# A change to a kernel

A Trainium2 kernel in Tile for eight cores. Each change is traced through the code before it is run; then its result is given, and at the end why.

## The inputs

From the reference program:

~~~python
D_MODEL = 1024
BATCH = 1
SEQ = 512
DEPTH = 2
CTX_LEN = 256
GRID_W = 64
HEAD_DIM = 64
N_HEADS_A = (D_MODEL // 2) // HEAD_DIM
N_KV_A = N_HEADS_A // 4
GQA_GROUP = N_HEADS_A // N_KV_A
WINDOW = 128
BLOCK = 128
BAND = BLOCK + 2 * WINDOW
CONV_CH = D_MODEL // 4
CONV_W = 3
DIFF_DIM = 32
N_HEADS_C = (D_MODEL // 4) // (2 * DIFF_DIM)
N_EXPERTS = 16
EXPERT_FF = D_MODEL
CAPACITY_FACTOR = 2
ROPE_THETA = 10000.0
EPS = 1e-6
NEG_INF = -1e30
A_Q = N_HEADS_A * HEAD_DIM
A_KV = N_KV_A * HEAD_DIM
C_QK = N_HEADS_C * 2 * DIFF_DIM
C_V = N_HEADS_C * 2 * DIFF_DIM
PROJ_SPLITS = (A_Q, A_KV, A_KV, CONV_CH, CONV_CH, CONV_CH, C_QK, C_QK, C_V)
PROJ_DIM = A_Q + 2 * A_KV + 3 * CONV_CH + 2 * C_QK + C_V
MIX_DIM = A_Q + CONV_CH + C_V
kernel_name = 'hybrid_parallel_heads_ec_moe_dit'
_drawn_inputs = setup_float32
def setup_float32(seed: int = 0) -> dict:
    key = jax.random.key(0)
    ks = jax.random.split(key, 20)
    D = D_MODEL
    f32 = jnp.float32
    def nrm(k, shape, s):
        return jax.random.normal(k, shape, f32) * s
    return {
        'x': nrm(ks[0], (BATCH, SEQ, D), 1.0),
        'c': nrm(ks[1], (BATCH, D), 1.0),
        'ctx': nrm(ks[2], (BATCH, CTX_LEN, D), 1.0),
        'c_ctx': nrm(ks[3], (D,), 1.0),
        'w_ada': nrm(ks[4], (DEPTH, D, 6 * D), 0.5 * D ** -0.5),
        'b_ada': nrm(ks[5], (DEPTH, 6 * D), 0.02),
        'norm1': 1.0 + nrm(ks[6], (DEPTH, D), 0.02),
        'norm2': 1.0 + nrm(ks[7], (DEPTH, D), 0.02),
        'w_in': nrm(ks[8], (DEPTH, D, PROJ_DIM), D ** -0.5),
        'w_out': nrm(ks[9], (DEPTH, MIX_DIM, D), MIX_DIM ** -0.5),
        'attn_sink': nrm(ks[10], (DEPTH, N_HEADS_A), 0.5),
        'conv_w': nrm(ks[11], (DEPTH, CONV_W, CONV_CH), CONV_W ** -0.5),
        'diff_lambda': nrm(ks[12], (DEPTH, 4, DIFF_DIM), 0.1),
        'diff_subln': 1.0 + nrm(ks[13], (DEPTH, 2 * DIFF_DIM), 0.02),
        'router': nrm(ks[14], (DEPTH, D, N_EXPERTS), D ** -0.5),
        'w_gate': nrm(ks[15], (DEPTH, N_EXPERTS, D, EXPERT_FF), D ** -0.5),
        'w_up': nrm(ks[16], (DEPTH, N_EXPERTS, D, EXPERT_FF), D ** -0.5),
        'w_down': nrm(ks[17], (DEPTH, N_EXPERTS, EXPERT_FF, D), EXPERT_FF ** -0.5),
        'norm_final': 1.0 + nrm(ks[18], (D,), 0.02),
    }
def setup_float32(seed=0):
    import zlib
    import numpy as np
    out = dict(_drawn_inputs(seed))
    spreads = {}
    factors = {'norm1': 5.367,
     'norm2': 6.235,
     'attn_sink': 8.0,
     'diff_subln': 190.915,
     'norm_final': 23.819,
     'diff_lambda': 2.739}
    for name, (base, spread) in spreads.items():
        noise = np.random.default_rng([zlib.crc32(name.encode()), seed]).standard_normal(out[name].shape)
        drawn = base * np.exp(spread * noise) if base else spread * noise
        out[name] = __import__('jax').numpy.asarray(drawn.astype(out[name].dtype))
    for name, factor in factors.items():
        out[name] = (out[name] * factor).astype(out[name].dtype)
    return out
def setup_inputs():
    return {k: jnp.asarray(v).astype(jnp.bfloat16) for k, v in setup_float32(0).items()}
~~~

## The kernel

This version passes the check below. Parts that the changes do not touch are left out, as marked.

~~~python
import math
from contextlib import ExitStack
import ml_dtypes
import numpy as np
import concourse.bass as bass
import concourse.tile as tile
from concourse import mybir
F32 = mybir.dt.float32
BF = mybir.dt.bfloat16
I32 = mybir.dt.int32
ALU = mybir.AluOpType
ACT = mybir.ActivationFunctionType
AX = mybir.AxisListType
G8 = [list(range(8))]
EPS = 1e-6
NEG = -1e30
AXES = ("core_a", "core_b", "hbm")
NPBF = ml_dtypes.bfloat16
DEPTH = 3
def input_shard_spec():
    return {
        "x": (None, AXES, None),
        "ctx": (None, AXES, None),
        "w_ada": (None, None, AXES),
        "b_ada": (None, AXES),
        "w_gate": (None, AXES, None, None),
        "w_up": (None, AXES, None, None),
        "w_down": (None, AXES, None, None),
    }
def _angles(n):
    inv = 10000.0 ** (-np.arange(0, n, 2, dtype=np.float32) / np.float32(n))
    t = np.arange(512)
    row = (t // 64).astype(np.float32)
    col = (t % 64).astype(np.float32)
    return row[:, None] * inv[None, :], col[:, None] * inv[None, :]
def _rope_tables(d):
# ... lines 37 to 45 left out
    swap = np.zeros((d, d), np.float32)
# ... lines 47 to 51 left out
    return np.tile(cos, (rep, 1)), np.tile(sin, (rep, 1)), np.kron(np.eye(rep, dtype=np.float32), swap)
def _constants():
# ... lines 54 to 65 left out
    iota = np.tile(np.arange(64, dtype=np.float32), (128, 1))
# ... lines 67 to 72 left out
    i2c = np.zeros((128, 64), np.float32)
# ... lines 74 to 81 left out
    selc = np.zeros((128, 14, 128), np.float32)
# ... lines 83 to 94 left out
    for be in range(12):
# ... lines 96 to 102 left out
        selc=selc.reshape(128, 14 * 128).astype(NPBF),
        sel36=sel36.astype(NPBF),
    )
def kernel(tc, ins, outs):
# ... lines 107 to 111 left out
    V, A, PE, mm = nc.vector, nc.scalar, nc.tensor, nc.tensor.matmul
    def bc(ap, shape):
        return ap.to_broadcast(shape)
    with ExitStack() as es:
        es.enter_context(tc.manual_schedule(engines={mybir.EngineType.SP}))
        wp = es.enter_context(tc.sbuf_pool(name="wp", bufs=1))
        sp = es.enter_context(tc.sbuf_pool(name="sp", bufs=1))
        st = es.enter_context(tc.sbuf_pool(name="st", bufs=1))
        psum = {"n": 0, "wide": False}
        def psum_layout(wide):
            if "stack" in psum:
                psum["stack"].close()
            psum["stack"] = ExitStack()
            psum["pool"] = psum["stack"].enter_context(tc.psum_pool(name=f"pp{psum['n']}", bufs=1))
            psum["n"] += 1
            psum["wide"] = wide
        psum_layout(False)
        es.callback(lambda: psum["stack"].close())
        def ps(name, dt=F32):
            return psum["pool"].tile(
                [128, 1024 if dt == F32 else 2048], dt, name=name, tag="ps", bufs=3 if psum["wide"] else 2
            )
        def pb(name, dt=F32):
            if psum["wide"] and name == "warm":
                return ps(name, dt)
            second = name.startswith("po") or name in ("psqA1", "psqx1", "psc", "plg", "pb2")
            tag, bufs = (("po" if second else "pt"), 1) if psum["wide"] else ("pb", 4)
            return psum["pool"].tile([128, 512 if dt == F32 else 1024], dt, name=name, tag=tag, bufs=bufs)
        def allgather(name, dst, src, pattern, kind="repeat", sizes=None):
            sizes = sizes or ({"a": 16} if "(b a)" in pattern else None)
            with tc.collective(replica_groups=G8, shared_outs=[dst], sems=1, stream=name) as cc:
                (s,) = cc.sems
                inc = cc.remote_dma_broadcast_einops(dst, src, remote_sem=s, **{kind: pattern}, sizes=sizes)
                return cc.wait_inc(s, inc, acquire=[dst])
        def pe_order():
            return tc.manual_schedule(engines={mybir.EngineType.PE})
        def warm(cnt, src=None):
            w = pb("warm")
            for _ in range(cnt):
                mm(w[:, 0:512], ident, trib[:] if src is None else src, start=True, stop=True)
        def nosync(later, earlier, why):
            tc.add_manual_dep(
                later.ins, earlier.ins.name,
                mybir.DependencyInfo(mybir.DependencyClass.NoSync, mybir.DependencyReason.DATA),
                reason=why,
            )
        def after(later, earlier, why):
            tc.add_manual_dep(
                later.ins, earlier.ins.name,
                mybir.DependencyInfo(mybir.DependencyClass.Sync, mybir.DependencyReason.DATA),
                reason=why,
            )
        chain, gates = [], {}
        def wload(o, i):
            d = nc.sync.dma_start(out=o, in_=i)
            if len(chain) >= DEPTH:
                after(d, chain[-DEPTH], "bounded weight stream")
            chain.append(d)
            return d
        def wt(name):
            return wp.tile([128, 4096], BF, name=name, tag="w", bufs=13)
# ... lines 173 to 185 left out
        def load_win(l, between=None):
            wi = ins["w_in"][l].rearrange("(k p) n -> p k n", p=128)
            def tl(nm):
                return wt(f"win{l}{nm}")[:].rearrange("p (k n) -> p k n", k=8)
            t = tl("kk")
# ... lines 191 to 243 left out
        bfc = sp.tile([128, 396], BF, name="bfc")
        nc.sync.dma_start(out=bfc[:], in_=cst["bfc"][:, :])
        ident, ones, i2, i2c, nkb = bfc[:, 0:128], bfc[:, 128:256], bfc[:, 256:320], bfc[:, 320:384], bfc[:, 384:396]
        crow = sp.tile([16, 128], BF, name="crow")
        nc.sync.dma_start(out=crow[0:8, :], in_=ins["c"][0].rearrange("(k p) -> k p", p=128))
        nc.sync.dma_start(out=crow[8:16, :], in_=ins["c_ctx"].rearrange("(k p) -> k p", p=128))
        brow = sp.tile([12, 128], BF, name="brow")
        nc.sync.dma_start(out=brow[:], in_=ins["b_ada"].rearrange("l (k p) -> (l k) p", p=128))
        xin = st.tile([96, 1024], BF, name="xin", tag="ht")
        nc.scalar.dma_start(out=xin[0:64, :], in_=ins["x"][0, :, :])
        nc.scalar.dma_start(out=xin[64:96, :], in_=ins["ctx"][0, :, :])
        LN, EXP = "natural_log_exp_and_others", "exp_and_others"
        A.preload_act_table_set(LN)
        ada = load_ada(0)
        vrow = sp.tile([54, 128], BF, name="vrow")
# ... lines 259 to 267 left out
        sinkb = sp.tile([128, 16], BF, name="sinkb")
        lamb = sp.tile([128, 256], BF, name="lamb")
        nc.gpsimd.dma_start(out=sinkb[:], in_=ins["attn_sink"].rearrange("l h -> (l h)").partition_broadcast(128))
        nc.gpsimd.dma_start(out=lamb[:], in_=ins["diff_lambda"].rearrange("l a d -> (l a d)").partition_broadcast(128))
        epsb = sp.tile([128, 1], F32, name="epsb")
        V.memset(epsb[:], EPS)
        f32c = sp.tile([128, 384 + 64 + 96], F32, name="f32c")
        swA, swC, bd = (f32c[:, i * 128:(i + 1) * 128] for i in range(3))
        iota, ind = f32c[:, 384:448], f32c[0:2, 448:544]
        selc = sp.tile([128, 14, 128], BF, name="selc")
        sel36 = sp.tile([36, 12], BF, name="sel36")
        rope = sp.tile([128, 4, 64], F32, name="rope")
        maskt = sp.tile([128, 512], BF, name="maskt")
        trib = sp.tile([128, 512], BF, name="trib")
        rout = sp.tile([128, 2, 8, 16], BF, name="rout")
        def load_consts():
            wload(f32c[:], cst["f32c"][:, :])
            wload(
                rope[:].rearrange("p a c -> p (a c)"),
                cst["rope"][bass.ds(pid, 1), :, :].rearrange("o p f -> (o p) f"),
            )
        def load_selc():
            wload(selc[:].rearrange("p a b -> p (a b)"), cst["selc"][:, :])
# ... lines 291 to 306 left out
        def rsqrt(v, n, scale, np_=128):
            y = st.tile([128, n], F32, name="rsy", tag="rsy", bufs=2)
            t = st.tile([128, n], F32, name="rst", tag="rst", bufs=2)
            ln = A.activation(t[0:np_], v, ACT.Ln, bias=epsb[0:np_], scale=scale)
            if table:
                nosync(ln, table[-1], "table")
            A.activation(y[0:np_], t[0:np_], ACT.Exp, scale=-0.5)
            return y[0:np_]
        HALVES, PARTS = ((0, 4), (4, 8)), ((0, 5), (5, 8))
        def square(sq, n, a, b):
            A.activation(sq[:, a:b, 0:n], xT[:, a:b, 0:n], ACT.Square)
        def new_sq():
            return st.tile([128, 8, 96], BF, name="sq", tag="sq")
        def stat(sq, n):
            pss = pb("pss")
            for k in range(8):
                mm(pss[:, 0:n], ones, sq[:, k, 0:n], start=(k == 0), stop=(k == 7))
            return rsqrt(pss[:, 0:n], n, 1.0 / 1024)
        def stat_rows(sq, n):
            pss = pb("psr")
            for k in range(8):
                mm(pss[0:n, 0:1], sq[:, k, 0:n], ones[:, 0:1], start=(k == 0), stop=(k == 7))
            return rms_rows(pss, n)
        def rms_rows(pss, n):
            return rsqrt(pss[0:n, 0:1], 1, 1.0 / 1024, n)
        def scale_feat(dst, src, a_, n, k0, k1, op=ALU.mult):
            for a, b, s in [s for s in segs_all if s[0] < n]:
                V.tensor_tensor(
                    dst[:, k0:k1, a:b], src[:, :, a:b], bc(a_[:, k0:k1, s:s + 1], [128, k1 - k0, b - a]), op
                )
        def new_split():
            return st.tile([128, 8, 96], BF, name="hh", tag="hh"), st.tile([128, 8, 96], BF, name="hl", tag="hl")
        def split(hh, hl, h, n, a, b):
            A.activation(hh[:, a:b, 0:n], h[:, a:b, 0:n], ACT.Copy)
            V.tensor_tensor(hl[:, a:b, 0:n], h[:, a:b, 0:n], hh[:, a:b, 0:n], ALU.subtract)
        def by_r(dst, src, r, a, b):
            V.tensor_tensor(dst[:, a:b], src[:, a:b], bc(r.unsqueeze(1), [128, b - a, 96]), ALU.mult)
        def norm_mod(md, first, sq):
# ... lines 345 to 347 left out
            else:
                h = st.tile([128, 8, 96], F32, name="h", tag="h")
# ... lines 350 to 361 left out
        def modulation_mm(l, ada):
            pm = pb(f"pm{l}")
            for k in range(8):
                for t in range(6):
                    mm(
                        pm[:, t * 4:t * 4 + 4], ada[k // 4][:, k % 4, t * 128:(t + 1) * 128],
                        sT[:, k].rearrange("p z s -> p (z s)"), start=(k == 0 and t == 0), stop=(k == 7 and t == 5),
                    )
            return pm
        def modulation(l, pm, between=None):
            pmv = pm[:, 0:24].rearrange("p (t z s) -> p t z s", z=2, s=2)
            mo = sp.tile([128, 6, 2], F32, name=f"mo{l}")
            V.tensor_tensor(mo[:], pmv[:, :, 0], bc(bT[:, l].unsqueeze(2), [128, 6, 2]), ALU.add)
            V.tensor_tensor(mo[:], mo[:], pmv[:, :, 1], ALU.add)
            md = sp.tile([128, 8, 12], F32, name=f"md{l}")
# ... lines 377 to 383 left out
            for i, nt in ((1, n1T), (4, n2T)):
                a = sp.tile([128, 8, 2], F32, name=f"modA{l}{i}")
# ... lines 386 to 392 left out
        def router_bias(l, md):
            bh = sp.tile([128, 2, 8, 2], BF, name=f"bh{l}")
            V.tensor_copy(bh[:, 0], md["B2"])
            V.tensor_tensor(bh[:, 1], md["B2"], bh[:, 0], ALU.subtract)
            p1 = pb("pb1")
            for k in range(8):
                for z in range(2):
                    mm(p1[0:2, 0:16], bh[:, z, k, :], rout[:, l, k, :], start=(k + z == 0), stop=(k + z == 8))
            bw = sp.tile([2, 16], F32, name=f"bw{l}")
            V.tensor_copy(bw[:], p1[0:2, 0:16])
            p2 = pb("pb2")
            mm(p2[0:96, 0:16], ind, bw[:], start=True, stop=True)
            lb = sp.tile([96, 16], F32, name=f"lb{l}")
            V.tensor_copy(lb[:], p2[0:96, 0:16])
            md["lb"] = lb
        with tc.manual_schedule(
            engines={mybir.EngineType.PE, mybir.EngineType.DVE, mybir.EngineType.Activation}
        ):
            xT = sp.tile([128, 8, 96], F32, name="xT")
# ... lines 412 to 420 left out
            cT = sp.tile([128, 16], F32, name="cT")
            V.tensor_copy(cT[:], pc0[:, 0:16])
            sg = sp.tile([128, 16], F32, name="sg")
# ... lines 424 to 427 left out
            sT = sp.tile([128, 8, 2, 2], BF, name="sT")
# ... lines 429 to 431 left out
            h0 = st.tile([128, 8, 96], F32, name="h", tag="h")
# ... lines 433 to 436 left out
            bT_ = sp.tile([128, 12], F32, name="bT")
# ... lines 438 to 442 left out
            vT = sp.tile([128, 54], F32, name="vT")
# ... lines 444 to 450 left out
        sinkx = sp.tile([128, 2, 4], BF, name="sinkx")
        sinkc = sp.tile([128, 2], BF, name="sinkc")
        rowf = sp.tile([128, 2], F32, name="rowf")
        rowfc = sp.tile([128, 1], F32, name="rowfc")
        def small_rows():
            skv = sinkb[:].rearrange("p (l i h) -> p l i h", l=2, h=2)
            V.tensor_copy(sinkx[0:64], skv[0:64, :, :, 0])
            V.tensor_copy(sinkx[64:128], skv[64:128, :, :, 1])
            skc = sinkb[:, 0:8].rearrange("p (g h) -> p g h", g=2)
            for i in range(4):
                V.tensor_copy(sinkc[32 * i:32 * i + 32], skc[32 * i:32 * i + 32, :, i])
            lm = sp.tile([128, 2, 2, 32], F32, name="lm")
            lbv = lamb[:].rearrange("p (l a b d) -> p l a b d", l=2, a=2, b=2)
            lams = sp.tile([128, 2, 2], F32, name="lams")
            for l in range(2):
                V.tensor_tensor(lm[:, l], lbv[:, l, :, 0, :], lbv[:, l, :, 1, :], ALU.mult)
            V.tensor_reduce(lams[:], lm[:], AX.X, ALU.add)
            A.activation(lams[:], lams[:], ACT.Exp)
            for l in range(2):
                li = 0.8 - 0.6 * math.exp(-0.3 * l)
                V.memset(rowf[0:64, l:l + 1], 1.0)
                V.tensor_tensor(rowf[64:128, l:l + 1], lams[64:128, l, 1:2], lams[64:128, l, 0:1], ALU.subtract)
                V.tensor_scalar(rowf[64:128, l:l + 1], rowf[64:128, l:l + 1], -li, None, ALU.add)
                if l == 0:
                    for i in range(4):
                        s = slice(32 * i, 32 * i + 32)
                        if i % 2 == 0:
                            V.memset(rowfc[s], 1.0)
                        else:
                            V.tensor_tensor(rowfc[s], lams[s, 0, 1:2], lams[s, 0, 0:1], ALU.subtract)
                            V.tensor_scalar(rowfc[s], rowfc[s], -li, None, ALU.add)
        hal = sp.tile([128, 10, 8], F32, name="hal")
        V.memset(hal[:], 0.0)
        SA, SC = 64 ** -0.5, 32 ** -0.5
        def layer(l, md, win, wout, moe, mid, sq1):
# ... lines 486 to 492 left out
            def proj(o, w, nt=96):
                for k in range(8):
                    mm(o[:, 0:nt], w[:, k], hh[:, k, 0:nt], start=(k == 0), stop=False)
                    mm(o[:, 0:nt], w[:, k], hl[:, k, 0:nt], start=False, stop=(k == 7))
            def rotate(x, pr, groups):
                rt = st.tile([128, 6, 64], F32, name="rt", tag="rt")
                pv = pr[:, 0:384].rearrange("p (a b) -> p a b", b=64)
                for a, b, c in groups:
                    V.tensor_tensor(rt[:, a:b], pv[:, a:b], bc(rope[:, c + 1:c + 2], [128, b - a, 64]), ALU.mult)
                    V.tensor_tensor(x[:, a:b, 0:64], x[:, a:b, 0:64], bc(rope[:, c:c + 1], [128, b - a, 64]), ALU.mult)
                a, b = groups[0][0], groups[-1][1]
                V.tensor_tensor(x[:, a:b, 0:64], x[:, a:b, 0:64], rt[:, a:b], ALU.add)
            def swap(pr, x, groups):
                for a, b, c in groups:
                    mm(pr[:, a * 64:b * 64], swC if c else swA, x[:, a:b, 0:64], start=True, stop=True)
            def halves_out(dst, src, w):
                A.activation(dst[:, 0:w], src[:, 0:w], ACT.Copy)
                V.tensor_copy(dst[:, w:2 * w], src[:, w:2 * w])
# ... lines 511 to 513 left out
            kf = st.tile([128, 3, 96], F32, name="kf", tag="kf")
            A.activation(kf[:].rearrange("p a b -> p (a b)"), pk[:, 0:288], ACT.Copy)
            pq = ps("pq")
            qf = st.tile([128, 6, 96], F32, name="qf", tag="ht")
# ... lines 518 to 531 left out
            k2 = st.tile([128, 2, 3, 96], BF, name="k2", tag="k2")
# ... lines 533 to 544 left out
            ks = st.tile([128, 6, 96], BF, name="ks", tag="ks")
            A.activation(ks[:, 0:3].rearrange("p a b -> p (a b)"), pks[0][:, 0:288], ACT.Copy)
            ks_done = V.tensor_copy(ks[:, 3:6].rearrange("p a b -> p (a b)"), pks[1][:, 0:288])
            kall = sp.tile([128, 8, 6, 96], BF, name=f"kall{l}", tag="big1")
# ... lines 549 to 552 left out
            vs = st.tile([96, 2, 384], BF, name="vs", tag="vs")
            after(A.activation(vs[:, 0], pvv[0:96, 0:384], ACT.Copy), ks_done, "keys first")
            V.tensor_tensor(vs[:, 1], pvv[0:96, 0:384], vs[:, 0], ALU.subtract)
            vall = sp.tile([128, 6, 2, 384], BF, name=f"vall{l}", tag="big2")
# ... lines 557 to 559 left out
            )
            after(gates[f"wout{l}"], vwait, "exchange first")
            qx = st.tile([128, 2, 6, 64], BF, name="qx", tag="qx")
            qc = st.tile([128, 2, 6, 32], BF, name="qc", tag="qc")
            def split_q(a, b):
                A.activation(qx[:, 0, a:b], qf[:, a:b, 0:64], ACT.Copy)
                V.tensor_tensor(qx[:, 1, a:b], qf[:, a:b, 0:64], qx[:, 0, a:b], ALU.subtract)
                if not last:
                    A.activation(qc[:, 0, a:b], qf[:, a:b, 64:96], ACT.Copy)
                    V.tensor_tensor(qc[:, 1, a:b], qf[:, a:b, 64:96], qc[:, 0, a:b], ALU.subtract)
            def cproj(i):
                o = i * 96 if i < 5 else 0
                proj(pcv[i // 5][:, o:o + 96], win[f"c{i}"], n)
# ... lines 573 to 579 left out
            for hd in range(4):
                for z in range(2):
                    for j in range(2):
                        o = (hd % 2) * 256 + z * 128 + j * 64
                        mm(psq[hd // 2][:, o:o + 64], selc[:, (hd % 2) * 2 + j], qx[:, z, 4 + hd // 2, :], start=True, stop=True)
            qsC = st.tile([128, 4, 2, 128], BF, name="qsC", tag="scr0")
            A.activation(qsC[:, 0:2].rearrange("p a b c -> p (a b c)"), psq[0][:, 0:512], ACT.Copy)
            V.tensor_copy(qsC[:, 2:4].rearrange("p a b c -> p (a b c)"), psq[1][:, 0:512])
            gb = st.tile([128, 2, 96], F32, name="gb", tag="gb")
            up = st.tile([128, 2, 100], F32, name="up", tag="up")
            cin = st.tile([128, 2, 96], F32, name="cin", tag="cin")
            hs = st.tile([128, 2, 4], F32, name="hs", tag="hs")
            if last:
                V.memset(up[:], 0.0)
                V.memset(hs[:], 0.0)
            A.activation(cin[:, :, 0:n], pcv[0][:, 0:192].rearrange("p (a b) -> p a b", a=2)[:, :, 0:n], ACT.Copy)
            A.activation(gb[:, :, 0:n], pcv[0][:, 192:384].rearrange("p (a b) -> p a b", a=2)[:, :, 0:n], ACT.Copy)
            for c, o in ((0, 384), (1, 0)):
                for a, b, d in ((0, 64, 1), (64, 96, 67)):
                    if a < n:
                        V.tensor_tensor(up[:, c, d:d + b - a], pcv[c][:, o + a:o + b], cin[:, c, a:b], ALU.mult)
            for i, j in ((0, 1), (1, 64), (2, 67), (3, 98)):
                if not last or i < 2:
                    V.tensor_copy(hs[:, :, i:i + 1], up[:, :, j:j + 1])
            allgather("hal", hal[:, 1:9, :], hs[:].rearrange("p c j -> p (c j)"), "R p f -> S p R f")
            for h in range(4):
                proj(pq[:, h * 96:h * 96 + 96], win[f"qA{h}"], n)
            A.activation(
                qf[:, 0:4, 0:n], pq[:, 0:384].rearrange("p (a b) -> p a b", a=4)[:, :, 0:n], ACT.Copy, scale=SA
            )
            qsA = st.tile([128, 4, 2, 128], BF, name="qsA", tag="scr1")
            if l == 0:
                with tc.issue_after(ks_done.ins):
                    small_rows()
            kv_ = kall[:].rearrange("p r t (b a) -> p t b r a", a=16)
            exps = []
            def softmax_rows(S, w, sink, rf):
                ww = w + 1 if sink else w
                nm = st.tile([128, 1], F32, name="nm", tag="nm", bufs=4)
                V.tensor_reduce(nm[:], S[:, 0:ww], AX.X, ALU.max, negate=True)
                P = st.tile([128, 776], BF, name="P", tag="P", bufs=3)
                sm = st.tile([128, 1], F32, name="sm", tag="sm", bufs=4)
                exps.append(A.activation(P[:, 0:ww], S[:, 0:ww], ACT.Exp, bias=nm[:], accum_out=sm[:]))
                V.reciprocal(sm[:], sm[:])
                if rf is None:
                    V.tensor_scalar(P[:, 0:w], P[:, 0:w], sm[:], None, ALU.mult)
                else:
                    V.tensor_scalar(P[:, 0:w], P[:, 0:w], sm[:], rf, ALU.mult, ALU.mult)
                return P
            def flip(P, w):
                pt = pb("pt", BF)
                for b in range(w // 128):
                    PE.transpose(pt[:, b * 128:(b + 1) * 128], P[:, b * 128:(b + 1) * 128], ident)
                PT = st.tile([128, 768], BF, name="PT", tag="PT", bufs=3)
                A.activation(PT[:, 0:w], pt[:, 0:w], ACT.Copy)
                return PT
            def flip_sum(P, w, i2_):
                pt = pb("pt")
                for b in range(w // 128):
                    mm(pt[:, b * 64:(b + 1) * 64], P[:, b * 128:(b + 1) * 128], i2_, start=True, stop=True)
                PT = st.tile([128, 768], BF, name="PT", tag="PT", bufs=3)
                A.activation(PT[:, 0:w // 2], pt[:, 0:w // 2], ACT.Copy)
                return PT
            VA = lambda b, z, g: vall[:, b, z, g * 64:(g + 1) * 64]
            VC = lambda b, z, h: vall[:, b, z, 128 + h * 64:128 + (h + 1) * 64]
            def pv_heads(dst, PT, pitch, c0, c1, lhs, b0, nbk):
                for i in range(nbk):
                    for z in range(2):
                        mm(
                            dst, lhs(b0 + i, z), PT[:, i * pitch + c0:i * pitch + c1],
                            start=(i == 0 and z == 0), stop=(i == nbk - 1 and z == 1),
                        )
            yh = st.tile([128, 8, 96], BF, name="yh", tag="yh")
            yl = st.tile([128, 8, 96], BF, name="yl", tag="yl")
            yT = st.tile([128, 2, 96], F32, name="yT", tag="yT")
            if not last:
                qsx = st.tile([128, 1024], BF, name="qsx", tag="vs")
                qsCc = qsx[:, 0:512].rearrange("p (h z m) -> p h z m", h=4, z=2)
                qsAc = qsx[:, 512:1024].rearrange("p (g z m) -> p g z m", g=2, z=2)
            def pair_queries():
                psq = pb("psqA0"), pb("psqA1")
                for i in range(4):
                    for z in range(2):
                        for hl_ in range(2):
                            o = (i % 2) * 256 + z * 128 + hl_ * 64
                            mm(psq[i // 2][:, o:o + 64], selc[:, 8 + hl_], qx[:, z, i, :], start=True, stop=True)
                A.activation(qsA[:, 0:2].rearrange("p a b c -> p (a b c)"), psq[0][:, 0:512], ACT.Copy)
                V.tensor_copy(qsA[:, 2:4].rearrange("p a b c -> p (a b c)"), psq[1][:, 0:512])
            def ctx_queries():
                psq = pb("psqx0"), pb("psqx1")
                for hd in range(4):
                    for z in range(2):
                        for j in range(2):
                            o = hd * 128 + z * 64 + j * 32
                            mm(psq[0][:, o:o + 32], selc[:, (hd % 2) * 2 + j], qc[:, z, 4 + hd // 2, :], start=True, stop=True)
                for g in range(2):
                    for z in range(2):
                        for q in range(4):
                            o = g * 256 + z * 128 + q * 32
                            mm(psq[1][:, o:o + 32], selc[:, 8 + q % 2], qc[:, z, 2 * g + q // 2, :], start=True, stop=True)
                A.activation(qsx[:, 0:512], psq[0][:, 0:512], ACT.Copy)
                V.tensor_copy(qsx[:, 512:1024], psq[1][:, 0:512])
            def tile_C(h):
                u, hp = h // 2, (h % 2) * 64
                def score():
                    S = ps("S")
                    for z in range(2):
                        mm(S[:, 0:512], qsC[:, h, z, :], kv_[:, 2 + h, 0:4], start=(z == 0), stop=(z == 1))
                    for z in range(2):
                        mm(S[:, 512:768], qsC[:, h, z, :], kv_[:, 2 + h, 4:6], start=(z == 0), stop=(z == 1))
                    return S
                def values(PT):
                    po = pb("poC")
                    pv_heads(po[hp:hp + 64, 0:64], PT, 64, 0, 64, lambda b, z: VC(b, z, h), 0, 6)
                    V.tensor_copy(yT[hp:hp + 64, u, 0:64], po[hp:hp + 64, 0:64])
                return (
                    score, lambda S: softmax_rows(S, 768, False, rowf[:, l:l + 1]),
                    lambda P: flip_sum(P, 768, i2), values,
                )
            def tile_Cc(u):
                def score():
                    S = ps("Sc")
                    for hl_ in range(2):
                        h = 2 * u + hl_
                        for z in range(2):
                            mm(
                                S[hl_ * 64:hl_ * 64 + 64, 0:256], qsCc[:, h, z, :], kv_[:, 2 + h, 4:6],
                                start=(z == 0), stop=(z == 1),
                            )
                    return S
                def values(PT):
                    po = pb("poCc")
                    for hl_ in range(2):
                        pv_heads(
                            po[hl_ * 64:hl_ * 64 + 64, 0:32], PT, 64, hl_ * 32, hl_ * 32 + 32,
                            lambda b, z: VC(b, z, 2 * u + hl_), 4, 2,
                        )
                    V.tensor_copy(yT[:, u, 64:96], po[:, 0:32])
                return (
                    score, lambda S: softmax_rows(S, 256, False, rowfc[:]), lambda P: flip_sum(P, 256, i2c), values,
                )
            def tile_A(i):
                g = i // 2
                def score():
                    S = ps("S")
                    for z in range(2):
                        mm(S[:, 0:512], qsA[:, i, z, :], kv_[:, g, 0:4], start=(z == 0), stop=False)
                    mm(S[:, 0:512], ident, maskt[:], start=False, stop=True)
                    for z in range(2):
                        mm(S[:, 512:768], qsA[:, i, z, :], kv_[:, g, 4:6], start=(z == 0), stop=(z == 1))
                    mm(S[:, 768:769], ident, sinkx[:, l, i:i + 1], start=True, stop=True)
                    return S
                def values(PT):
                    po = pb("poA")
                    for hl_ in range(2):
                        pv_heads(
                            po[hl_ * 64:hl_ * 64 + 64, 0:64], PT, 128, hl_ * 64, hl_ * 64 + 64,
                            lambda b, z: VA(b, z, g), 0, 6,
                        )
                    A.activation(yh[:, i, 0:64], po[:, 0:64], ACT.Copy)
                    V.tensor_tensor(yl[:, i, 0:64], po[:, 0:64], yh[:, i, 0:64], ALU.subtract)
                return score, lambda S: softmax_rows(S, 768, True, None), lambda P: flip(P, 768), values
            def tile_Ac(g):
                def score():
                    S = ps("Sc")
                    for z in range(2):
                        mm(S[:, 0:256], qsAc[:, g, z, :], kv_[:, g, 4:6], start=(z == 0), stop=(z == 1))
                    mm(S[:, 256:257], ident, sinkc[:, g:g + 1], start=True, stop=True)
                    return S
                def values(PT):
                    po = pb("poAc")
                    for q in range(4):
                        pv_heads(
                            po[(q % 2) * 64:(q % 2) * 64 + 64, (q // 2) * 32:(q // 2) * 32 + 32],
                            PT, 128, q * 32, q * 32 + 32, lambda b, z: VA(b, z, g), 4, 2,
                        )
                    pov = po[:, 0:64].rearrange("p (h t) -> p h t", h=2)
                    A.activation(yh[:, 2 * g:2 * g + 2, 64:96], pov, ACT.Copy)
                    V.tensor_tensor(yl[:, 2 * g:2 * g + 2, 64:96], pov, yh[:, 2 * g:2 * g + 2, 64:96], ALU.subtract)
                return score, lambda S: softmax_rows(S, 256, True, None), lambda P: flip(P, 256), values
            def diff_norm():
                sqc = st.tile([128, 2, 96], F32, name="sqc", tag="sqc")
                A.activation(sqc[:, :, 0:n], yT[:, :, 0:n], ACT.Square)
                psc = pb("psc")
                mm(psc[:, 0:2 * n], bd, sqc[:, :, 0:n], start=True, stop=True)
                rc = rsqrt(psc[:, 0:2 * n], 2 * n, 1.0 / 64)
                sl = st.tile([128, 1], F32, name="sl", tag="sl")
                V.tensor_scalar(sl[:], slT[:, l:l + 1], 1.0 - li, None, ALU.mult)
                V.scalar_tensor_tensor(
                    yT[:, :, 0:n], yT[:, :, 0:n], sl[:], rc.rearrange("p (c t) -> p c t", c=2), ALU.mult, ALU.mult
                )
                A.activation(yh[:, 6:8, 0:n], yT[:, :, 0:n], ACT.Copy)
                V.tensor_tensor(yl[:, 6:8, 0:n], yT[:, :, 0:n], yh[:, 6:8, 0:n], ALU.subtract)
            def conv_out():
                hv = hal[:].rearrange("p r (c j) -> p r c j", c=2)
# ... lines 775 to 779 left out
                yc = st.tile([128, 2, 98], F32, name="yc", tag="yc")
                yt = st.tile([128, 2, 98], F32, name="yt", tag="yt")
                for c in range(2):
                    nc.gpsimd.tensor_scalar(yc[:, c], up[:, c, 0:98], cvT[:, l, 0, c:c + 1], None, ALU.mult)
                    for j in (1, 2):
                        nc.gpsimd.tensor_scalar(yt[:, c], up[:, c, j:j + 98], cvT[:, l, j, c:c + 1], None, ALU.mult)
                        nc.gpsimd.tensor_tensor(yc[:, c], yc[:, c], yt[:, c], ALU.add)
                nc.gpsimd.tensor_tensor(gb[:, :, 0:64], yc[:, :, 0:64], gb[:, :, 0:64], ALU.mult)
                if not last:
                    nc.gpsimd.tensor_tensor(gb[:, :, 64:96], yc[:, :, 66:98], gb[:, :, 64:96], ALU.mult)
            def conv_done():
                nosync(A.activation(yh[:, 4:6, 0:n], gb[:, :, 0:n], ACT.Copy), exps[-1], "attention first")
                V.tensor_tensor(yl[:, 4:6, 0:n], gb[:, :, 0:n], yh[:, 4:6, 0:n], ALU.subtract)
            C, CC, AA, AC = tile_C, tile_Cc, tile_A, tile_Ac
            pox_ = []
            def out_mm(d, k, start, stop):
                if not pox_:
                    pox_.append(ps("pox"))
                w = wout[k][:, d * 128:(d + 1) * 128]
                o = pox_[0][:, d * 128:d * 128 + n]
                mm(o, w, yh[:, k, 0:n], start=start, stop=False)
                mm(o, w, yl[:, k, 0:n], start=False, stop=stop)
            def out_part(ks):
                for k in ks:
                    for d in range(8):
                        out_mm(d, k, k == 4 and d % 4 == 0, False)
            if last:
                order = [C(0), C(1), C(2), C(3), AA(0), AA(1), AA(2), AA(3)]
                hooks = {2: conv_out, 5: conv_done, 6: diff_norm}
            else:
                order = [C(0), C(1), C(2), C(3), AA(0), AC(0), AA(1), CC(0), AA(2), CC(1), AC(1), AA(3)]
                hooks = {2: conv_out, 8: conv_done, 11: diff_norm}
            psum_layout(True)
            T = len(order)
            Ss = {t: order[t][0]() for t in range(3)}
            prq = pb("prqA")
            swap(prq, qf, ((0, 4, 0),))
            rotate(qf, prq, ((0, 4, 0),))
            split_q(0, 4)
            Ps, PTs = {}, {}
            for t in range(T + 2):
                if t < T:
                    Ps[t] = order[t][1](Ss.pop(t))
                if 1 <= t <= T:
                    PTs[t - 1] = order[t - 1][2](Ps.pop(t - 1))
                if t >= 2:
                    order[t - 2][3](PTs.pop(t - 2))
                if t == 1:
                    pair_queries()
                if t + 3 < T:
                    Ss[t + 3] = order[t + 3][0]()
                if t == 1 and not last:
                    ctx_queries()
                if t in hooks:
                    hooks[t]()
                if t >= T - 1:
                    out_part(((4, 5), (0, 1), (6, 7))[t - T + 1])
            router_bias(l, md)
            pox = pox_[0]
            for a, b in HALVES:
                for k in (2, 3):
                    for d in range(a, b):
                        out_mm(d, k, False, k == 3 and d == b - 1)
            gt = st.tile([128, 8, 96], F32, name="gt", tag="h")
            xa = st.tile([128, 8, 96], F32, name="xa", tag="xa")
# ... lines 845 to 847 left out
            for a, b in HALVES:
# ... lines 849 to 854 left out
                for k in range(a, b):
                    mm(plg[0:n, 0:16], hh[:, k, 0:n], rout[:, l, k, :], start=(k == 0), stop=False)
                for k in range(a, b):
                    mm(pss[0:n, 0:1], sq[:, k, 0:n], ones[:, 0:1], start=(k == 0), stop=(k == 7))
                for k in range(a, b):
                    mm(plg[0:n, 0:16], hl[:, k, 0:n], rout[:, l, k, :], start=False, stop=(k == 7))
            r2 = rms_rows(pss, n)
            aff = st.tile([96, 16], F32, name="aff", tag="aff")
            V.scalar_tensor_tensor(aff[0:n], plg[0:n, 0:16], r2, md["lb"][0:n], ALU.mult, ALU.add)
            lgm = st.tile([96, 1], F32, name="lgm", tag="lgm")
            V.tensor_reduce(lgm[0:n], aff[0:n], AX.X, ALU.max, negate=True)
            lgs = st.tile([96, 1], F32, name="lgs", tag="lgs")
            A.activation(aff[0:n], aff[0:n], ACT.Exp, bias=lgm[0:n], accum_out=lgs[0:n])
            V.reciprocal(lgs[0:n], lgs[0:n])
            aff_done = V.tensor_scalar(aff[0:n], aff[0:n], lgs[0:n], None, ALU.mult)
            affc = sp.tile([128, nb, 2], F32, name=f"affc{l}")
# ... lines 871 to 874 left out
            ht = st.tile([96, 1024], BF, name="ht", tag="ht")
# ... lines 876 to 881 left out
            h2 = sp.tile([128, nb, 1024], BF, name=f"h2{l}", tag="big1")
            hwait = allgather("h2", h2[:], ht[0:n, :], "R (b a) c -> S (R a) b c")
            after(gates[f"h{l}"], hwait, "exchange first")
            psum_layout(False)
            apc = st.tile([128, 6, 2, 3], BF, name="apc", tag="apc")
            are = st.tile([128, 6, 2], F32, name="are", tag="are")
# ... lines 888 to 895 left out
            apT = st.tile([36, 128], BF, name="apT", tag="apT")
# ... lines 897 to 907 left out
            ohx = st.tile([128, 4, 2, 64], BF, name="ohx", tag="ohx")
            ohc = st.tile([128, 2, 2, 32], BF, name="ohc", tag="ohc")
            blocks = ((0, 4),) if last else ((0, 4), (4, 2))
            def rank_of(e):
                rk = st.tile([128, 6], F32, name="rk", tag="rk", bufs=2)
                for b0, nbk in blocks:
# ... lines 914 to 916 left out
                    scr = st.tile(
# ... lines 918 to 939 left out
            def gather(e):
                xs = st.tile([128, 8, 96], BF, name="xs", tag=("xa", "qx")[e])
# ... lines 942 to 968 left out
            acts = [st.tile([128, 8, 96], BF, name="act", tag="P", bufs=3) for _ in range(2)]
            def gate_up(e, xs, fh):
# ... lines 971 to 981 left out
                th = st.tile([128, 4, 96], F32, name="th", tag="PT", bufs=3)
# ... lines 983 to 989 left out
            YX = st.tile([128, 1024], BF, name="YX", tag="ht")
            YC = st.tile([64, 1024], BF, name="YC", tag="vs")
            def down_both():
                for dh in range(2):
                    py = ps("py")
                    for f in range(8):
                        for e in range(2):
                            mm(
                                py[64 * e:64 * e + 64, 0:512], acts[e][:, f, 0:64],
                                moe["w_down", e, f // 4][:, f % 4, dh * 512:(dh + 1) * 512],
                                start=(f == 0), stop=(f == 7),
                            )
                    A.activation(YX[:, dh * 512:dh * 512 + 256], py[:, 0:256], ACT.Copy)
                    V.tensor_copy(YX[:, dh * 512 + 256:dh * 512 + 512], py[:, 256:512])
            def down(e):
                for dh in range(2):
                    py = ps("py")
# ... lines 1007 to 1032 left out
            gx = st.tile([128, 2], F32, name="gx", tag="gx")
# ... lines 1034 to 1044 left out
            WX = st.tile([128, 512], BF, name="WX", tag="WX")
            V.tensor_scalar(WX[:], pw[:, 0:512], gx[:, 0:1], None, ALU.mult)
            if not last:
# ... lines 1048 to 1050 left out
                WC = st.tile([64, 256], BF, name="WC", tag="WC")
# ... lines 1052 to 1063 left out
            for hf, (a, b) in enumerate(PARTS):
                psd = sp.tile([128, 8, b - a, n], BF, name=f"psd{l}{hf}", tag=("big2", "psd1")[hf])
# ... lines 1066 to 1085 left out
                prc = sp.tile([128, 8, (b - a) * n], BF, name=f"prc{l}{hf}", tag=("big1", "prc1")[hf])
# ... lines 1087 to 1090 left out
            if not last:
                after(gates["comb0"], cwait, "exchange first")
            warm(8)
            pac = ps("pac")
# ... lines 1095 to 1112 left out
        for nm, part in ((None, slice(0, 3)), ("wout1", slice(3, 9)), ("h1", slice(9, 12))):
# ... lines 1114 to 1117 left out
        def prefetch():
            nxt["md"] = modulation(1, modulation_mm(1, ada1))
        sq1 = layer(0, md0, win, wout, moe, prefetch, None)
        sqf = layer(1, nxt["md"], win1, wout1, moe1, lambda: None, sq1)
        t = st.tile([128, 8, 96], F32, name="ft", tag="h")
# ... lines 1123 to 1131 left out
        fo = st.tile([64, 1024], BF, name="fo", tag="ht")
# ... lines 1133 to 1140 left out
~~~

## The check

Each version is built for the chip and then run in the instruction-level simulator with its race detector on. The run must end, and the outputs must be finite and agree with the reference within bounds. A version can fail by a data race, a semaphore race, a deadlock, NaN or inf, wrong values, a read of memory that it has not written, or a refusal by the build. The simulator fills memory that was never written with NaN and refuses most reads of bytes that still belong to an earlier tile. Tile gives a tile its slot at its first write; tiles of one tag take their slots in the order in which the code first writes them, while other ready work may be reordered; a deadlock over slots is found when the kernel is built.

## Change 1, to the kernel above

~~~diff
--- before.py
+++ after.py
@@ -612,14 +612,15 @@
                 with tc.issue_after(ks_done.ins):
                     small_rows()
             kv_ = kall[:].rearrange("p r t (b a) -> p t b r a", a=16)
-            exps = []
-            def softmax_rows(S, w, sink, rf):
+            def soft_exp(S, w, sink):
                 ww = w + 1 if sink else w
                 nm = st.tile([128, 1], F32, name="nm", tag="nm", bufs=4)
                 V.tensor_reduce(nm[:], S[:, 0:ww], AX.X, ALU.max, negate=True)
                 P = st.tile([128, 776], BF, name="P", tag="P", bufs=3)
                 sm = st.tile([128, 1], F32, name="sm", tag="sm", bufs=4)
-                exps.append(A.activation(P[:, 0:ww], S[:, 0:ww], ACT.Exp, bias=nm[:], accum_out=sm[:]))
+                A.activation(P[:, 0:ww], S[:, 0:ww], ACT.Exp, bias=nm[:], accum_out=sm[:])
+                return P, sm
+            def soft_scale(P, sm, w, rf):
                 V.reciprocal(sm[:], sm[:])
                 if rf is None:
                     V.tensor_scalar(P[:, 0:w], P[:, 0:w], sm[:], None, ALU.mult)
@@ -665,20 +666,22 @@
                             mm(psq[i // 2][:, o:o + 64], selc[:, 8 + hl_], qx[:, z, i, :], start=True, stop=True)
                 A.activation(qsA[:, 0:2].rearrange("p a b c -> p (a b c)"), psq[0][:, 0:512], ACT.Copy)
                 V.tensor_copy(qsA[:, 2:4].rearrange("p a b c -> p (a b c)"), psq[1][:, 0:512])
-            def ctx_queries():
-                psq = pb("psqx0"), pb("psqx1")
+            def ctx_queries_C():
+                psq = pb("psqx0")
                 for hd in range(4):
                     for z in range(2):
                         for j in range(2):
                             o = hd * 128 + z * 64 + j * 32
-                            mm(psq[0][:, o:o + 32], selc[:, (hd % 2) * 2 + j], qc[:, z, 4 + hd // 2, :], start=True, stop=True)
+                            mm(psq[:, o:o + 32], selc[:, (hd % 2) * 2 + j], qc[:, z, 4 + hd // 2, :], start=True, stop=True)
+                A.activation(qsx[:, 0:512], psq[:, 0:512], ACT.Copy)
+            def ctx_queries_A():
+                psq = pb("psqx1")
                 for g in range(2):
                     for z in range(2):
                         for q in range(4):
                             o = g * 256 + z * 128 + q * 32
-                            mm(psq[1][:, o:o + 32], selc[:, 8 + q % 2], qc[:, z, 2 * g + q // 2, :], start=True, stop=True)
-                A.activation(qsx[:, 0:512], psq[0][:, 0:512], ACT.Copy)
-                V.tensor_copy(qsx[:, 512:1024], psq[1][:, 0:512])
+                            mm(psq[:, o:o + 32], selc[:, 8 + q % 2], qc[:, z, 2 * g + q // 2, :], start=True, stop=True)
+                A.activation(qsx[:, 512:1024], psq[:, 0:512], ACT.Copy)
             def tile_C(h):
                 u, hp = h // 2, (h % 2) * 64
                 def score():
@@ -693,7 +696,7 @@
                     pv_heads(po[hp:hp + 64, 0:64], PT, 64, 0, 64, lambda b, z: VC(b, z, h), 0, 6)
                     V.tensor_copy(yT[hp:hp + 64, u, 0:64], po[hp:hp + 64, 0:64])
                 return (
-                    score, lambda S: softmax_rows(S, 768, False, rowf[:, l:l + 1]),
+                    score, lambda S: soft_exp(S, 768, False), lambda P, sm: soft_scale(P, sm, 768, rowf[:, l:l + 1]),
                     lambda P: flip_sum(P, 768, i2), values,
                 )
             def tile_Cc(u):
@@ -716,7 +719,7 @@
                         )
                     V.tensor_copy(yT[:, u, 64:96], po[:, 0:32])
                 return (
-                    score, lambda S: softmax_rows(S, 256, False, rowfc[:]), lambda P: flip_sum(P, 256, i2c), values,
+                    score, lambda S: soft_exp(S, 256, False), lambda P, sm: soft_scale(P, sm, 256, rowfc[:]), lambda P: flip_sum(P, 256, i2c), values,
                 )
             def tile_A(i):
                 g = i // 2
@@ -738,7 +741,7 @@
                         )
                     A.activation(yh[:, i, 0:64], po[:, 0:64], ACT.Copy)
                     V.tensor_tensor(yl[:, i, 0:64], po[:, 0:64], yh[:, i, 0:64], ALU.subtract)
-                return score, lambda S: softmax_rows(S, 768, True, None), lambda P: flip(P, 768), values
+                return score, lambda S: soft_exp(S, 768, True), lambda P, sm: soft_scale(P, sm, 768, None), lambda P: flip(P, 768), values
             def tile_Ac(g):
                 def score():
                     S = ps("Sc")
@@ -756,13 +759,16 @@
                     pov = po[:, 0:64].rearrange("p (h t) -> p h t", h=2)
                     A.activation(yh[:, 2 * g:2 * g + 2, 64:96], pov, ACT.Copy)
                     V.tensor_tensor(yl[:, 2 * g:2 * g + 2, 64:96], pov, yh[:, 2 * g:2 * g + 2, 64:96], ALU.subtract)
-                return score, lambda S: softmax_rows(S, 256, True, None), lambda P: flip(P, 256), values
+                return score, lambda S: soft_exp(S, 256, True), lambda P, sm: soft_scale(P, sm, 256, None), lambda P: flip(P, 256), values
+            staged = []
             def diff_norm():
                 sqc = st.tile([128, 2, 96], F32, name="sqc", tag="sqc")
                 A.activation(sqc[:, :, 0:n], yT[:, :, 0:n], ACT.Square)
                 psc = pb("psc")
                 mm(psc[:, 0:2 * n], bd, sqc[:, :, 0:n], start=True, stop=True)
-                rc = rsqrt(psc[:, 0:2 * n], 2 * n, 1.0 / 64)
+                staged.append(psc)
+            def diff_scale():
+                rc = rsqrt(staged[0][:, 0:2 * n], 2 * n, 1.0 / 64)
                 sl = st.tile([128, 1], F32, name="sl", tag="sl")
                 V.tensor_scalar(sl[:], slT[:, l:l + 1], 1.0 - li, None, ALU.mult)
                 V.scalar_tensor_tensor(
@@ -788,7 +794,7 @@
                 if not last:
                     nc.gpsimd.tensor_tensor(gb[:, :, 64:96], yc[:, :, 66:98], gb[:, :, 64:96], ALU.mult)
             def conv_done():
-                nosync(A.activation(yh[:, 4:6, 0:n], gb[:, :, 0:n], ACT.Copy), exps[-1], "attention first")
+                A.activation(yh[:, 4:6, 0:n], gb[:, :, 0:n], ACT.Copy)
                 V.tensor_tensor(yl[:, 4:6, 0:n], gb[:, :, 0:n], yh[:, 4:6, 0:n], ALU.subtract)
             C, CC, AA, AC = tile_C, tile_Cc, tile_A, tile_Ac
             pox_ = []
@@ -803,37 +809,47 @@
                 for k in ks:
                     for d in range(8):
                         out_mm(d, k, k == 4 and d % 4 == 0, False)
+            def rope_A():
+                prq = pb("prqA")
+                swap(prq, qf, ((0, 4, 0),))
+                rotate(qf, prq, ((0, 4, 0),))
+                split_q(0, 4)
             if last:
                 order = [C(0), C(1), C(2), C(3), AA(0), AA(1), AA(2), AA(3)]
-                hooks = {2: conv_out, 5: conv_done, 6: diff_norm}
+                before = {0: [rope_A], 1: [pair_queries]}
+                hooks = {0: [conv_out], 4: [conv_done], 5: [diff_norm]}
+                early = {6: diff_scale}
+                parts = {6: (4, 5), 7: (0, 6), 8: (7, 1)}
             else:
-                order = [C(0), C(1), C(2), C(3), AA(0), AC(0), AA(1), CC(0), AA(2), CC(1), AC(1), AA(3)]
-                hooks = {2: conv_out, 8: conv_done, 11: diff_norm}
+                order = [C(0), C(1), C(2), C(3), CC(0), CC(1), AA(0), AC(0), AA(1), AC(1), AA(2), AA(3)]
+                before = {0: [ctx_queries_C, rope_A], 2: [pair_queries, ctx_queries_A]}
+                hooks = {0: [conv_out], 7: [conv_done, diff_norm]}
+                early = {8: diff_scale}
+                parts = {9: (4, 5), 10: (6, 7), 11: (0, 1)}
             psum_layout(True)
-            T = len(order)
-            Ss = {t: order[t][0]() for t in range(3)}
-            prq = pb("prqA")
-            swap(prq, qf, ((0, 4, 0),))
-            rotate(qf, prq, ((0, 4, 0),))
-            split_q(0, 4)
-            Ps, PTs = {}, {}
-            for t in range(T + 2):
-                if t < T:
-                    Ps[t] = order[t][1](Ss.pop(t))
-                if 1 <= t <= T:
-                    PTs[t - 1] = order[t - 1][2](Ps.pop(t - 1))
-                if t >= 2:
-                    order[t - 2][3](PTs.pop(t - 2))
-                if t == 1:
-                    pair_queries()
-                if t + 3 < T:
-                    Ss[t + 3] = order[t + 3][0]()
-                if t == 1 and not last:
-                    ctx_queries()
-                if t in hooks:
-                    hooks[t]()
-                if t >= T - 1:
-                    out_part(((4, 5), (0, 1), (6, 7))[t - T + 1])
+            with tc.manual_schedule(engines={mybir.EngineType.DVE, mybir.EngineType.Activation}):
+                T = len(order)
+                Ss = {t: order[t][0]() for t in range(3)}
+                Es, Ps, PTs = {0: order[0][1](Ss[0])}, {}, {}
+                for t in range(T + 2):
+                    if t + 1 < T:
+                        Es[t + 1] = order[t + 1][1](Ss.pop(t + 1))
+                    if t < T:
+                        Ps[t] = order[t][2](*Es.pop(t))
+                    if 1 <= t <= T:
+                        PTs[t - 1] = order[t - 1][3](Ps.pop(t - 1))
+                    if t in early:
+                        early[t]()
+                    if t >= 2:
+                        order[t - 2][4](PTs.pop(t - 2))
+                    for f in before.get(t, ()):
+                        f()
+                    if t + 3 < T:
+                        Ss[t + 3] = order[t + 3][0]()
+                    for f in hooks.get(t, ()):
+                        f()
+                    if t in parts:
+                        out_part(parts[t])
             router_bias(l, md)
             pox = pox_[0]
             for a, b in HALVES:
~~~

### Trace

**Step 1. The diff by hunk.**
- Hunk 1 splits `softmax_rows` into `soft_exp` (tags `nm`, `sm` with 4 slots, `P` with 3) and `soft_scale`, and drops `exps`.
- Hunk 2 splits `ctx_queries` into `_C` (`psqx0`, qsx[:, 0:512]) and `_A` (`psqx1`, qsx[:, 512:1024]). The second copy moves from VectorE to ScalarE.
- Hunks 3 to 6 turn each tile tuple into five callables. They also cut `diff_norm`, so `psc` is left in `staged` for `diff_scale`.
- Hunk 7 drops the `nosync` in `conv_done`.
- Hunk 8 adds `rope_A`, reorders the layer 0 tiles, replaces the hooks by `before`, `hooks`, `early` and `parts`, and puts the loop in a manual schedule of DVE and Activation.

**Step 2. PSUM slots.** With `wide` true, `ps` has three slots of two banks, and `pt` and `po` have one bank each, which is eight banks. `prqA`, `psqA0`, `psqx0` and the flips fall on `pt`. `psqA1`, `psqx1`, `psc` and the `po*` names fall on `po`.

**Step 3. Python plumbing.** `Es[0]` comes from `Ss[0]`, which stays in the dict unread; a Python key holds no slot, since a tile's release depends on its accessors. Trip t pops `Ss` at t+1 and unpacks `(P, sm)` into the two-argument lambda. The unchanged tail `return P` now ends `soft_scale`. Index 3 is the flip and index 4 is `values`. No printed line still names `exps` or `softmax_rows`.

**Step 4. S, P and sm slots.** Before the loop S0, S1 and S2 fill `ps`, and exp 0 reads S0. At t=0 exp 1 reads S1, then S3 is written into S0's slot, whose reader came earlier. At t=5, S8 takes S5's slot; exp 5 ran at t=4. P0 to P2 fill `P` by t=1. P3 comes at t=2, and P0's last reader is the flip at t=1. `sm` for tile 4 is made at t=3, after the reciprocal and scale of tile 0 at t=0. Every slot wait points backwards in code order.

**Step 5. Layer 0, t=0.** `ctx_queries_C` reads qc[:, z, 4] and qc[:, z, 5]. Are they written yet? The earlier `qsC` matmuls read qx[:, z, 4 + hd // 2], and `split_q` writes qx and qc for the same range when `not last`. The call itself is in omitted lines, but the only printed call afterwards, `split_q(0, 4)`, cannot supply index 4, so the earlier call must. `qsx` shares tag `vs` with the exchanged values; its first write waits for the send from `vs`, issued much earlier. After the ScalarE copy frees `psqx0`, `rope_A` takes `pt`. `swap` reads qf[:, 0:4] before `rotate` rewrites it, and `split_q` then fills qx and qc 0 to 3.

**Step 6. Layer 0 query operands.** S4 is CC(0), written at t=1, and S5 is CC(1) at t=2; both read `qsCc`, filled at t=0. At t=2 `pair_queries` uses `pt` after flip 1 was copied and `po` after values 0 were copied. `ctx_queries_A` then takes `po` after the VectorE copy of `psqA1`. S6 = AA(0) is written at t=3 and S7 = AC(0) at t=4, after both qsA halves and `qsAc` exist. The ScalarE copy from PSUM to bf16 in SBUF is legal: the Trainium skill's PSUM page lets ScalarE read PSUM.

**Step 7. Last layer query operands.** `rope_A` runs at t=0 and `pair_queries` at t=1, both before S4 = AA(0) is written later in t=1. The context halves are neither written nor read there, since no CC or AC tile is in the order.

**Step 8. Does `psc` deadlock on `po`?** In layer 0 `diff_norm` runs in `hooks[7]`, after values 5 at t=7. At t=8, exp 9, scale 8 and flip 7 touch in PSUM only `ps` and `pt`. Then `early[8]` reads `psc` before values 6 write a new `po`. In the last layer the hook at t=5 and `early[6]` enclose the same stretch, ahead of values 4. The order of the two calls, `early[t]()` above `order[t - 2][4]`, closes it; the reverse order would have stalled ScalarE and VectorE.

**Step 9. Is yT complete at `diff_norm`?** Layer 0: tiles 0 to 3 write columns 0 to 64 by t=5, and CC(0) and CC(1) write 64 to 96 at t=6 and t=7. Last layer: tile 3 writes at t=5, and n limits the read to 0 to 64. In both, `values` precedes the hook in its trip.

**Step 10. Output projection.** Layer 0 at t=9 takes `pox` after S11 (t=8); it uses S9's slot, read at t=8. Parts: (4,5) after `conv_done` at t=7; (6,7) at t=10 after `diff_scale`; (0,1) at t=11. For k=0 and 1 the writers are AA(0) at t=8, AC(0) at t=9 and AA(1) at t=10. Last layer: (4,5) at t=6 after t=4; (0,6) at t=7, AA(0) at t=6 and `diff_scale` at t=6; (7,1) at t=8, AA(1) at t=7. `pox` follows S7 there. k=2 and 3 come after the loop. The first part starts with k=4, so `start` at d=0 and d=4 clears each of the two banks once. Per the Trainium skill's PSUM page, later matmuls without the first flag overwrite where bits are clear and add where set. Each k appears once.

**Step 11. In-order VectorE and ScalarE against remote data.** `conv_out` moves to t=0 and needs `hal`; part of it is left out. If VectorE reads `hal` there, it stalls for other cores' sends. Those depend on `hs`, computed before the loop on every core, so no core's send depends on its own stalled trip. `conv_done` then waits on gpsimd's `gb`. The removed `nosync` was only an ordering edge; the read of `gb` still carries its data dependency.

**Step 12. Work outside the manual block.** `small_rows` is traced earlier and is not in the new block. `rowf`, `rowfc` and `sinkx` carry data dependencies into scale 0, scale 4 and S6, and none of `small_rows` needs attention results. Nested manual schedules already occur: the PE, DVE and Activation block sits inside the SP one. `rsqrt`'s `table` edge names an instruction whose placement is left out; it is already recorded when the edge is added, so it points back.

**Step 13. Values.** Scale factors and widths match tile by tile: 768 with `rowf`, 256 with `rowfc`, None for A tiles. Only the fp32 order of summation over k changes in the last layer, and only slightly.

**Step 14. Weighing.** No step found a fault. The riskiest new access is the held `psc` in the single `po` bank under an in-order ScalarE; `early[t]()` standing before `values` closes it. Remaining doubt rests on left-out lines of `conv_out` and `table`. The forecast is that the version passes.

Verdict before the run: it passes the check (chance of passing: 83 in 100).

### Result

The version passed the check.

## Why change 1 passed

A near version deadlocked:

~~~text
concourse.bass_interp.DeadlockException: Deadlock detected!
Tile h20_1634 (needed by I-1636, InstRemoteDMABroadcastHostgenTriggerAnt from kernel.py::142) is waiting for a slot of tag 'big1' of pool 'sp' (bufs=1); all of that tag's slots are held by kall0_574.
Tile poA_1190 (needed by I-1191, InstMatmult from kernel.py::649) is waiting for a slot of tag 'po' of pool 'pp1' (bufs=1); all of that tag's slots are held by psc_1176.
If the tiles on a line above must be live at the same time, raise bufs= for their tag or give some of them another tag.
[cut]
~~~

From that version to this one:

~~~diff
--- before.py
+++ after.py
@@ -818,10 +818,12 @@
                 order = [C(0), C(1), C(2), C(3), AA(0), AA(1), AA(2), AA(3)]
                 before = {0: [rope_A], 1: [pair_queries]}
-                hooks = {0: [conv_out], 4: [conv_done], 5: [diff_norm], 6: [diff_scale]}
+                hooks = {0: [conv_out], 4: [conv_done], 5: [diff_norm]}
+                early = {6: diff_scale}
                 parts = {6: (4, 5), 7: (0, 6), 8: (7, 1)}
             else:
                 order = [C(0), C(1), C(2), C(3), CC(0), CC(1), AA(0), AC(0), AA(1), AC(1), AA(2), AA(3)]
                 before = {0: [ctx_queries_C, rope_A], 2: [pair_queries, ctx_queries_A]}
-                hooks = {0: [conv_out], 7: [conv_done, diff_norm], 8: [diff_scale]}
+                hooks = {0: [conv_out], 7: [conv_done, diff_norm]}
+                early = {8: diff_scale}
                 parts = {9: (4, 5), 10: (6, 7), 11: (0, 1)}
             psum_layout(True)
@@ -837,4 +839,6 @@
                     if 1 <= t <= T:
                         PTs[t - 1] = order[t - 1][3](Ps.pop(t - 1))
+                    if t in early:
+                        early[t]()
                     if t >= 2:
                         order[t - 2][4](PTs.pop(t - 2))
~~~

Two printed lines decide it: under the wide layout `pb` gives names starting with `po`, and `psc`, one slot: `("po" if second else "pt"), 1`. The old `diff_norm` wrote `psc` and read it in the same hook. The change holds it across a trip: in layer 0 from the hook at t=7 to t=8, in the last layer from t=5 to t=6.

At t=8 the first new `po` tile is that of `order[6]`, AA(0). `early[t]()` stands above `order[t - 2][4](PTs.pop(t - 2))`, so the `Ln` that reads `psc` is issued before the copy of `poA` to `yh`. In between, exp 9, scale 8 and flip 7 need no `po` slot.

The near version put `diff_scale` in `hooks[8]`, after `values`. Its message says that `poA_1190`, needed by the matmul I-1191, waits for the slot held by `psc_1176`. The likely cycle: the matmul needs `psc` released; its release needs the `Ln`; on the manually ordered ScalarE the `Ln` stands behind the copy that reads `poA`. The `big1` line, with `kall0_574` still held, is likely downstream: later attention tiles cannot finish reading it. The message gives the slot rule and the holder; the engine order comes from the code.

The trace in hindsight. The forecast was right. Step 8 decided it and named the true line, including that the reverse order stalls; the near version's message agrees.

Step 13 is false in "Only the fp32 order of summation over k changes in the last layer": layer 0 changes as well, from 4,5,0,1,6,7,2,3 to 4,5,6,7,0,1,2,3. The last layer becomes 4,5,0,6,7,1,2,3. The sums stay the same apart from rounding.

Steps 11 and 12 rested on left-out lines, for `conv_out` and for the placement behind `table`; step 5 inferred the earlier `split_q` call. The pass settles these doubts for the build and simulator. It does not settle the chip, which is not run.

To carry over. When a PSUM tile's write and read are split across loop trips and its tag has one slot, list every tile of that tag first written in between, and check that the held tile's reader is issued before the next tile's reader on an engine kept in code order.
